# A change to a kernel

A Trainium2 kernel in Tile for eight cores. Each change is traced through the code before it is run; then its result is given, and at the end why.

## The inputs

From the reference program:

~~~python
D_MODEL = 2048
BATCH = 1
SEQ = 256
DEPTH = 1
CHUNK = 64
H_A = 8
DK_A = 128
DV_A = 128
D_A = H_A * DK_A
H_B = 8
DH_B = 128
D_B = H_B * DH_B
N_PAST_CHUNKS = 8
BAND = N_PAST_CHUNKS + 1
REL_FUTURE = CHUNK - 1
REL_PAST = 2 * CHUNK - 1
N_REL = REL_FUTURE + REL_PAST + 1
D_FF = -(-8 * D_MODEL // (3 * 256)) * 256
N_IN = 4 * D_A + 3 * D_B + 2 * D_MODEL
EPS = 1e-6
kernel_name = "hybrid_hgrn2_chunkattn_gated_block"
_drawn_inputs = setup_float32
def setup_float32(seed: int = 0) -> dict:
    key = jax.random.key(0)
    ks = jax.random.split(key, 16)
    f32 = jnp.float32
    def nrm(k, shape, scale):
        return jax.random.normal(k, shape, f32) * scale
    return {
        "x": nrm(ks[0], (BATCH, SEQ, D_MODEL), 1.0),
        "w_in": nrm(ks[1], (DEPTH, D_MODEL, N_IN), D_MODEL ** -0.5),
        "b_gate": nrm(ks[2], (DEPTH, 2 * D_MODEL), 0.02),
        "norm_mix": 1.0 + nrm(ks[3], (DEPTH, D_MODEL), 0.02),
        "norm_ffn": 1.0 + nrm(ks[4], (DEPTH, D_MODEL), 0.02),
        "hgrn_lb_logits": nrm(ks[5], (DEPTH + 1, D_A), 0.5),
        "hgrn_out_gain": 1.0 + nrm(ks[6], (DEPTH, D_A), 0.02),
        "q_gain": 1.0 + nrm(ks[7], (DEPTH, DH_B), 0.02),
        "k_gain": 1.0 + nrm(ks[8], (DEPTH, DH_B), 0.02),
        "rel_bias": nrm(ks[9], (DEPTH, H_B, N_REL), 0.1),
        "w_proj_a": nrm(ks[10], (DEPTH, D_A, D_MODEL), D_A ** -0.5),
        "w_proj_b": nrm(ks[11], (DEPTH, D_B, D_MODEL), D_B ** -0.5),
        "w_out": nrm(ks[12], (DEPTH, D_MODEL, D_MODEL), D_MODEL ** -0.5),
        "w_ffn_in": nrm(ks[13], (DEPTH, D_MODEL, 2 * D_FF), D_MODEL ** -0.5),
        "w_ffn_out": nrm(ks[14], (DEPTH, D_FF, D_MODEL), D_FF ** -0.5),
    }
def setup_float32(seed=0):
    import zlib
    import numpy as np
    out = dict(_drawn_inputs(seed))
    spreads = {}
    factors = {'b_gate': 8.0,
     'norm_mix': 5.508,
     'norm_ffn': 16.623,
     'hgrn_lb_logits': 2.881,
     'hgrn_out_gain': 7.943,
     'q_gain': 8.0,
     'k_gain': 8.0,
     'rel_bias': 24.472}
    for name, (base, spread) in spreads.items():
        noise = np.random.default_rng([zlib.crc32(name.encode()), seed]).standard_normal(out[name].shape)
        drawn = base * np.exp(spread * noise) if base else spread * noise
        out[name] = __import__('jax').numpy.asarray(drawn.astype(out[name].dtype))
    for name, factor in factors.items():
        out[name] = (out[name] * factor).astype(out[name].dtype)
    return out
def setup_inputs():
    return {k: jnp.asarray(v).astype(jnp.bfloat16) for k, v in setup_float32(0).items()}
~~~

## The kernel

This version passes the check below.

~~~python
import numpy as np
import ml_dtypes
from concourse import bass, mybir
ACT = mybir.ActivationFunctionType
OP = mybir.AluOpType
BF = mybir.dt.bfloat16
F32 = mybir.dt.float32
AX = mybir.AxisListType
GROUPS = [list(range(8))]
EIGHT = ("core_a", "core_b", "hbm")
EPS = 1e-6
D = 2048
KT = 16
FH = 704
DEPTH = 4
SYNC = mybir.DependencyInfo(mybir.DependencyClass.Sync, mybir.DependencyReason.DATA)
LEVELS = (128, 64, 32, 16, 8, 4, 2, 1)
C_ID, C_J, C_ONE, C_MASK, C_Z, C_BLK = 0, 128, 256, 384, 576, 960
def input_shard_spec():
    return {
        "norm_ffn": (None, EIGHT),
        "hgrn_lb_logits": (None, EIGHT),
        "hgrn_out_gain": (None, EIGHT),
        "rel_bias": (None, EIGHT, None),
        "w_proj_a": (None, None, EIGHT),
        "w_proj_b": (None, None, EIGHT),
        "w_out": (None, None, EIGHT),
        "w_ffn_out": (None, None, EIGHT),
    }
def _constants():
    c = np.zeros((128, 1088), np.float32)
    c[:, C_ID : C_ID + 128] = np.eye(128)
    c[:, C_J : C_J + 128] = np.eye(128)[::-1]
    c[:, C_ONE : C_ONE + 128] = 1.0
    s = (np.arange(128) % 32)[:, None]
    t = np.arange(32)[None, :]
    for j, b in enumerate((16, 8, 4, 2, 1)):
        ok = (s // (2 * b) == t // (2 * b)) & (s % (2 * b) < b) & (t % (2 * b) >= b)
        c[:, C_MASK + 32 * j : C_MASK + 32 * j + 32] = ok
    c[:, C_MASK + 160 : C_MASK + 192] = s == t
    c[:, C_Z + 128 : C_Z + 256] = np.eye(128)
    c[:, C_BLK : C_BLK + 128] = (np.arange(128)[:, None] // 32) == (np.arange(128)[None, :] // 32)
    return c.astype(ml_dtypes.bfloat16)
def kernel(tc, ins, outs):
    nc = tc.nc
    V, S, P, T, Q = nc.vector, nc.scalar, nc.gpsimd, nc.tensor, nc.sync
    out = outs[0]
    consts = nc.inline_tensor(_constants(), name="consts_tab")
    relx = nc.dram_tensor("relx", [384], BF)
    with (
        tc.sbuf_pool(name="sb", bufs=1) as sb,
        tc.psum_pool(name="psA", bufs=4) as psA,
        tc.psum_pool(name="psB", bufs=4) as psB,
    ):
        def bank(pool=psA):
            return pool.tile([128, 512], F32, name="bank", tag="bank")
        def bankb():
            return bank(psB)
        pid_q = nc.sync.partition_id()
        def tl(shape, dt, name, tag=None):
            return sb.tile(shape, dt, name=name, tag=tag or name)
        cst = tl([128, 1088], BF, "cst")
        ident = cst[:, C_ID : C_ID + 128]
        anti = cst[:, C_J : C_J + 128]
        ones = cst[:, C_ONE : C_ONE + 128]
        mask = cst[:, C_MASK : C_MASK + 192]
        blk = cst[:, C_BLK : C_BLK + 128]
        w_fq = tl([128, 2, KT, 128], BF, "w_fq", "s_fq")
        w_b = tl([128, 3, KT, 128], BF, "w_b", "s_b")
        w_ig = tl([128, 2, KT, 128], BF, "w_ig", "s_ig")
        w_g = tl([128, KT, 512], BF, "w_g", "s_g")
        w_pa = tl([128, 8, 256], BF, "w_pa")
        w_pb = tl([128, 8, 256], BF, "w_pb")
        w_o = tl([128, KT, 256], BF, "w_o")
        w_fhi = tl([128, KT, 2, 320], BF, "w_fhi")
        w_half = tl([128, KT, 2, 64], BF, "w_half", "s_half")
        w_flo = tl([128, KT, 2, 384], BF, "w_flo")
        x_own = tl([128, 2, 256], BF, "x_own")
        x_sb = tl([128, 2, D], BF, "x_sb", "s_x")
        hT = tl([128, KT, 256], BF, "hT", "s_h")
        rmix = tl([16, 128], BF, "rmix")
        rows = tl([16, 128], BF, "rows")
        gmix = tl([128, 16], F32, "gmix")
        cols = tl([128, 16], F32, "cols")
        onesf = tl([128, 256], F32, "onesf")
        V.memset(onesf[:], 1.0)
        mhalf = tl([128, 4], F32, "mhalf")
        V.memset(mhalf[:], -0.5)
        def rpow(dst, src):
            n = src.shape[-1]
            P.tensor_scalar(dst, src, EPS, None, OP.add)
            P.tensor_tensor(dst, dst, mhalf[:, 0:n], OP.pow)
        order = []
        def load(dst, src, after=None):
            i = Q.dma_start(out=dst, in_=src).ins
            for dep in ([order[-DEPTH].name] if len(order) >= DEPTH else []) + ([after.name] if after else []):
                tc.add_manual_dep(i, dep, SYNC, reason="load order")
            order.append(i)
            return i
        S.dma_start(out=cst[:, 0:128], in_=consts[:, 0:128])
        S.dma_start(out=rmix[:], in_=ins["norm_mix"][0, :].rearrange("(k p) -> k p", p=128))
        tc.keep_in_program_order(S.preload_act_table_set("exp_and_others"))
        for h in range(2):
            for c in range(2):
                Q.dma_start(out=x_sb[:, h, 1024 * c : 1024 * c + 1024], in_=ins["x"][0, 128 * h : 128 * h + 128, 1024 * c : 1024 * c + 1024])
        rel_row = tl([1, 384], BF, "rel_row")
        gain_bc = tl([128, 128], BF, "gain_bc")
        V.memset(rows[:], 0.0)
        def small_loads():
            Q.dma_start(out=rows[6:8], in_=ins["hgrn_lb_logits"][:, :])
            Q.dma_start(out=rows[0:2], in_=ins["norm_ffn"][0, :].rearrange("(k p) -> k p", p=128))
            for j in range(2):
                Q.dma_start(
                    out=rows[2 + 2 * j : 4 + 2 * j],
                    in_=ins["b_gate"][0, bass.ds(pid_q * 256 + D * j, 256)].rearrange("(k p) -> k p", p=128),
                )
            Q.dma_start(out=rows[8:9], in_=ins["q_gain"][:, :])
            Q.dma_start(out=rows[9:10], in_=ins["k_gain"][:, :])
            Q.dma_start(out=rel_row[:, 64:255], in_=ins["rel_bias"][0, :, :])
            Q.dma_start(out=gain_bc[:], in_=ins["hgrn_out_gain"][0, :].partition_broadcast(128))
            Q.dma_start(out=cst[:, 128:1088], in_=consts[:, 128:1088])
        wi = ins["w_in"][0].rearrange("(k p) n -> p k n", p=128)
        def load_heads(dst, types):
            for k in range(0, KT, 4):
                for i, ty in enumerate(types):
                    load(dst[:, i, k : k + 4], wi[:, k : k + 4, bass.ds(pid_q * 128 + 1024 * ty, 128)])
        load_heads(w_fq, (1, 0))
        small_loads()
        load_heads(w_b, (4, 5, 6))
        load_heads(w_ig, (2, 3))
        for k in range(0, KT, 4):
            for j in range(2):
                load(
                    w_g[:, k : k + 4, 256 * j : 256 * j + 256],
                    wi[:, k : k + 4, bass.ds(pid_q * 256 + 7168 + D * j, 256)],
                )
        def load_proj():
            for w, nm in ((w_pb, "w_proj_b"), (w_pa, "w_proj_a")):
                for k in range(0, 8, 4):
                    load(w[:, k : k + 4], ins[nm][0].rearrange("(k p) n -> p k n", p=128)[:, k : k + 4])
        def load_out(after):
            load(
                x_own[:],
                ins["x"][0, :, bass.ds(pid_q * 256, 256)].rearrange("(h p) n -> p h n", p=128),
                after,
            )
            for k in range(0, KT, 4):
                load(w_o[:, k : k + 4], ins["w_out"][0].rearrange("(k p) n -> p k n", p=128)[:, k : k + 4])
        wf = ins["w_ffn_in"][0].rearrange("(k p) n -> p k n", p=128)
        def load_ffn(hi, ks, after):
            t, c0, w = (w_fhi, 384, 320) if hi else (w_flo, 0, 384)
            for k in ks:
                for u in range(2):
                    load(t[:, k : k + 2, u], wf[:, k : k + 2, bass.ds(pid_q * FH + 5632 * u + c0, w)], after)
                    after = None
        load_proj()
        trow = tl([1, 128], BF, "trow")
        srow = tl([1, 128], BF, "srow")
        V.memset(trow[:], 0.0)
        V.memset(trow[:, 0:64], 1.0)
        V.memset(srow[:], 0.0)
        V.memset(srow[:, 64:128], -1e30)
        pc = bankb()
        T.matmul(pc[:, 0:16], rmix[:], ident[0:16, 0:16], start=True, stop=True)
        V.tensor_copy(gmix[:], pc[:, 0:16])
        ss = tl([128, 2], F32, "ss")
        rstd = tl([128, 2], F32, "rstd")
        junk = tl([128, D], BF, "junk", "s_E")
        for h in range(2):
            S.activation(junk[:], x_sb[:, h], ACT.Square, scale=D**-0.5, accum_out=ss[:, h : h + 1])
            rpow(rstd[:, h : h + 1], ss[:, h : h + 1])
        for h in range(2):
            for g4 in range(4):
                pt = bank()
                for j in range(4):
                    k = 4 * g4 + j
                    T.matmul(pt[:, 128 * j : 128 * j + 128], x_sb[:, h, 128 * k : 128 * k + 128], ident, start=True, stop=True)
                if (h, g4) in ((1, 1), (1, 3)):
                    for j in range(4):
                        k = 4 * g4 + j
                        S.activation(hT[:, k, 128 * h : 128 * h + 128], pt[:, 128 * j : 128 * j + 128], ACT.Copy, scale=gmix[:, k : k + 1])
                else:
                    V.tensor_tensor(
                        hT[:, 4 * g4 : 4 * g4 + 4, 128 * h : 128 * h + 128],
                        pt[:].rearrange("p (k t) -> p k t", k=4),
                        gmix[:, 4 * g4 : 4 * g4 + 4].unsqueeze(2).to_broadcast([128, 4, 128]),
                        OP.mult,
                    )
        diag = tl([128, 256], F32, "diag")
        pR = bankb()
        for h in range(2):
            w = slice(128 * h, 128 * h + 128)
            V.tensor_scalar(diag[:, w], ident, rstd[:, h : h + 1], None, OP.mult)
            T.matmul(pR[:, w], onesf[:, 0:128], diag[:, w], start=True, stop=True)
        R = tl([128, 256], F32, "R")
        S.copy(R[:], pR[:, 0:256])
        T.matmul(pc[:, 16:32], rows[:], ident[0:16, 0:16], start=True, stop=True)
        V.tensor_copy(cols[:], pc[:, 16:32])
        hbg = tl([128, 4], F32, "hbg")
        V.tensor_scalar(hbg[:], cols[:, 2:6], 0.5, None, OP.mult)
        lb = tl([128, 8], F32, "lb")
        V.tensor_tensor(lb[:, 0:1], cols[:, 7:8], cols[:, 6:7], OP.subtract)
        S.activation(lb[:, 0:1], lb[:, 0:1], ACT.Exp)
        V.tensor_scalar(lb[:, 0:1], lb[:, 0:1], 1.0, None, OP.add)
        V.reciprocal(lb[:, 1:2], lb[:, 0:1])
        V.tensor_scalar(lb[:, 2:3], lb[:, 1:2], 0.5, 0.5, OP.mult, OP.add)
        V.tensor_scalar(lb[:, 3:4], lb[:, 1:2], -0.5, 0.5, OP.mult, OP.add)
        V.tensor_scalar(lb[:, 4:5], lb[:, 1:2], -0.25, 0.25, OP.mult, OP.add)
        V.tensor_scalar(lb[:, 5:6], lb[:, 1:2], 0.25, -0.25, OP.mult, OP.add)
        c1, c2, c4, nc4 = (lb[:, i : i + 1] for i in (2, 3, 4, 5))
        qk = tl([128, 1], F32, "qk")
        V.tensor_tensor(qk[:], cols[:, 8:9], cols[:, 9:10], OP.mult)
        V.tensor_scalar(qk[:], qk[:], 128.0**-0.5, None, OP.mult)
        V.tensor_copy(rel_row[:, 0:64], rel_row[:, 64:65].to_broadcast([1, 64]))
        V.tensor_copy(rel_row[:, 255:384], rel_row[:, 254:255].to_broadcast([1, 129]))
        Q.dma_start(out=relx[:].rearrange("(o n) -> o n", o=1), in_=rel_row[:])
        G = tl([128, 256], BF, "G")
        Q.dma_start(out=G[:], in_=bass.AP(relx, 0, [[1, 128], [1, 256]]))
        pfq = [bank() for _ in range(2)]
        for k in range(KT):
            for i in range(2):
                T.matmul(pfq[i][:, 0:256], w_fq[:, i, k], hT[:, k], start=k == 0, stop=k == KT - 1)
        xfq = tl([128, 2, 256], F32, "xfq")
        th = tl([128, 2, 256], F32, "th")
        lf = tl([128, 256], F32, "lf")
        V.tensor_tensor(xfq[:, 0], pfq[0][:, 0:256], R[:], OP.mult)
        S.activation(th[:, 0], xfq[:, 0], ACT.Tanh, scale=0.5)
        tc.keep_in_program_order(S.preload_act_table_set("natural_log_exp_and_others"))
        tc.keep_in_program_order(S.activation(lf[:], th[:, 0], ACT.Ln, bias=c1, scale=c2))
        tc.keep_in_program_order(S.preload_act_table_set("exp_and_others"))
        V.tensor_tensor(xfq[:, 1], pfq[1][:, 0:256], R[:], OP.mult)
        tc.keep_in_program_order(S.activation(th[:, 1], xfq[:, 1], ACT.Tanh, scale=0.5))
        b = tl([128, 256], F32, "b")
        V.tensor_tensor_scan(b[:], onesf[:], lf[:], 0.0, OP.mult, OP.add)
        k_ = tl([128, 256], BF, "k_")
        V.tensor_scalar(k_[:], th[:, 0], nc4, c4, OP.mult, OP.add)
        q_ = tl([128, 256], BF, "q_")
        V.scalar_tensor_tensor(q_[:], th[:, 1], 1.0, xfq[:, 1], OP.add, OP.mult)
        natB = [tl([128, 3, 128], BF, f"natB{h}") for h in range(2)]
        natI = [tl([128, 2, 128], BF, f"natI{h}") for h in range(2)]
        def project(dst, w, n):
            p = [bank() for _ in range(2)]
            for k in range(KT):
                for h in range(2):
                    T.matmul(p[h][:, 0 : 128 * n], hT[:, k, 128 * h : 128 * h + 128], w[:, :, k], start=k == 0, stop=k == KT - 1)
            pv = [t[:, 0 : 128 * n].rearrange("p (a c) -> p a c", a=n) for t in p]
            S.activation(dst[0][:], pv[0], ACT.Copy, scale=rstd[:, 0:1])
            V.tensor_scalar(dst[1][:], pv[1], rstd[:, 1:2], None, OP.mult)
        d = tl([128, 8, 256], F32, "d", "s_x")
        E_ = tl([128, 8, 256], BF, "E", "s_E")
        qke = tl([128, 16, 256], BF, "qke", "s_qk")
        qe, ke = qke[:, 0:8], qke[:, 8:16]
        def sides(ap, B):
            v = ap.rearrange("p (n w) -> p n w", w=2 * B)
            return v[:, :, 0:B], v[:, :, B : 2 * B]
        for l, B in enumerate(LEVELS):
            bl, br = sides(b[:], B)
            dl, dr = sides(d[:, l], B)
            mid = bl[:, :, B - 1 : B].to_broadcast([128, 128 // B, B])
            e1 = P if B in (32, 8, 2) else V
            e2 = P if B in (16, 4) else V
            e1.tensor_tensor(dl, mid, bl, OP.subtract)
            e2.tensor_tensor(dr, br, mid, OP.subtract)
        S.activation(E_[:, 0:3], d[:, 0:3], ACT.Exp)
        S.activation(E_[:, 3:8], d[:, 3:8], ACT.Exp)
        for l, B in enumerate(LEVELS[:3]):
            el, er = sides(E_[:, l], B)
            kl, _ = sides(k_[:], B)
            _, qr = sides(q_[:], B)
            V.tensor_tensor(sides(ke[:, l], B)[0], el, kl, OP.mult)
            V.tensor_tensor(sides(qe[:, l], B)[1], er, qr, OP.mult)
        V.tensor_tensor(ke[:, 3:8], E_[:, 3:8], k_[:].unsqueeze(1).to_broadcast([128, 5, 256]), OP.mult)
        V.tensor_tensor(qe[:, 3:8], E_[:, 3:8], q_[:].unsqueeze(1).to_broadcast([128, 5, 256]), OP.mult)
        project(natB, w_b, 3)
        anchors = {}
        def attention():
            s4 = tl([128, 4], F32, "s4")
            r4 = tl([128, 4], F32, "r4")
            jk = tl([128, 128], BF, "jk")
            for i in range(2):
                for h in range(2):
                    c = 2 * i + h
                    S.activation(jk[:], natB[h][:, i], ACT.Square, scale=128**-0.5, accum_out=s4[:, c : c + 1])
            rpow(r4[:], s4[:])
            qn = tl([128, 4, 128], BF, "qn")
            pt = bankb()
            for i in range(2):
                for h in range(2):
                    c = 2 * i + h
                    V.tensor_scalar(qn[:, c], natB[h][:, i], r4[:, c : c + 1], None, OP.mult)
                    T.matmul(pt[:, 128 * c : 128 * c + 128], qn[:, c], ident, start=True, stop=True)
            qT = tl([128, 256], BF, "qT")
            kT = tl([128, 256], BF, "kT")
            V.tensor_scalar(qT[:], pt[:, 0:256], qk[:], None, OP.mult)
            S.copy(kT[:], pt[:, 256:512])
            sc = bankb()
            for h, j in ((0, 0), (1, 0), (1, 1)):
                o = sc[:, 128 * (h + j) : 128 * (h + j) + 128]
                T.matmul(o, qT[:, 128 * h : 128 * h + 128], kT[:, 128 * j : 128 * j + 128], start=True, stop=False)
                T.matmul(o, G[:, 0:128] if j == h else G[:, 128:256], anti, start=False, stop=j != h)
                if j == h:
                    T.matmul(o, trow[:], srow[:], start=False, stop=True)
            mx = tl([128, 4], F32, "mx")
            pr = tl([128, 384], BF, "pr")
            for h in range(2):
                w = slice(128 * h, 128 + 256 * h)
                m, z = mx[:, h : h + 1], mx[:, 2 + h : 3 + h]
                V.reduce_max(m, sc[:, w], axis=AX.X)
                V.tensor_scalar(m, m, -1.0, None, OP.mult)
                S.activation(pr[:, w], sc[:, w], ACT.Exp, bias=m, accum_out=z)
                V.reciprocal(z, z)
                V.tensor_scalar(pr[:, w], pr[:, w], z, None, OP.mult)
            pp = bankb()
            for c in range(3):
                T.matmul(pp[:, 128 * c : 128 * c + 128], pr[:, 128 * c : 128 * c + 128], ident, start=True, stop=True)
            pT = tl([128, 384], BF, "pT")
            S.copy(pT[:], pp[:, 0:384])
            po = bankb()
            T.matmul(po[:, 0:128], natB[0][:, 2], pT[:, 0:128], start=True, stop=True)
            T.matmul(po[:, 128:256], natB[0][:, 2], pT[:, 128:256], start=True, stop=False)
            T.matmul(po[:, 128:256], natB[1][:, 2], pT[:, 256:384], start=False, stop=True)
            ys = tl([128, 256], BF, "ysB")
            anchors["yB"] = S.activation(ys[:], po[:, 0:256], ACT.Copy, scale=0.5).ins
            return ys
        def hgrn_scores():
            sc = bankb()
            V.memset(sc[:, 0:256], 0.0)
            sd = bankb()
            T.matmul(sc[:, 256:384], ke[:, 0, 0:128], qe[:, 0, 128:256], start=True, stop=True)
            xT = tl([128, 128], BF, "xT")
            S.copy(xT[:], sc[:, 256:384])
            for h in range(2):
                t0 = 128 * h
                T.matmul(sc[0:64, t0 + 64 : t0 + 128], ke[:, 1, t0 : t0 + 64], qe[:, 1, t0 + 64 : t0 + 128], start=True, stop=True)
                for m in range(2):
                    s0 = t0 + 64 * m
                    T.matmul(sc[64 * m : 64 * m + 32, s0 + 32 : s0 + 64], ke[:, 2, s0 : s0 + 32], qe[:, 2, s0 + 32 : s0 + 64], start=True, stop=True)
            for h in range(2):
                for m in range(4):
                    w = slice(128 * h + 32 * m, 128 * h + 32 * m + 32)
                    for j in range(6):
                        kk = ke[:, 3 + j, w] if j < 5 else k_[:, w]
                        qq = qe[:, 3 + j, w] if j < 5 else q_[:, w]
                        c = 192 * h + 32 * j
                        T.matmul(sd[32 * m : 32 * m + 32, c : c + 32], kk, qq, start=True, stop=True)
            mk = tl([128, 2, 6, 32], F32, "mk")
            V.tensor_tensor(
                mk[:],
                sd[:, 0:384].rearrange("p (h j t) -> p h j t", h=2, j=6),
                mask.rearrange("p (j t) -> p j t", j=6).unsqueeze(1).to_broadcast([128, 2, 6, 32]),
                OP.mult,
            )
            red = tl([128, 2, 32], F32, "red")
            V.reduce_sum(red[:], mk[:].rearrange("p h j t -> p h t j"), axis=AX.X)
            ex = tl([128, 2, 4, 32], F32, "ex")
            for h in range(2):
                V.tensor_tensor(ex[:, h], red[:, h].unsqueeze(1).to_broadcast([128, 4, 32]), blk.rearrange("p (m t) -> p m t", m=4), OP.mult)
            sT = tl([128, 2, 128], BF, "sT")
            V.tensor_tensor(sT[:], ex[:].rearrange("p h m t -> p h (m t)"), sc[:, 0:256].rearrange("p (h t) -> p h t", h=2), OP.add)
            return xT, sT
        def hgrn_out(xT, sT):
            gg = tl([128, 2, 128], F32, "gg")
            for h in range(2):
                S.activation(gg[:, h], natI[h][:, 1], ACT.Tanh, scale=0.5)
                V.scalar_tensor_tensor(gg[:, h], gg[:, h], 1.0, natI[h][:, 1], OP.add, OP.mult)
                V.tensor_tensor(gg[:, h], gg[:, h], gain_bc[:], OP.mult)
            po = bankb()
            T.matmul(po[:, 0:128], sT[:, 0], natI[0][:, 0], start=True, stop=True)
            T.matmul(po[:, 128:256], xT[:], natI[0][:, 0], start=True, stop=False)
            T.matmul(po[:, 128:256], sT[:, 1], natI[1][:, 0], start=False, stop=True)
            so = tl([128, 4], F32, "so")
            jk = tl([128, 128], BF, "jk2")
            ya = tl([128, 2, 128], BF, "ya")
            py = bankb()
            for h in range(2):
                S.activation(jk[:], po[:, 128 * h : 128 * h + 128], ACT.Square, scale=128**-0.5, accum_out=so[:, h : h + 1])
            rpow(so[:, 2:4], so[:, 0:2])
            for h in range(2):
                V.scalar_tensor_tensor(ya[:, h], po[:, 128 * h : 128 * h + 128], so[:, 2 + h : 3 + h], gg[:, h], OP.mult, OP.mult)
                T.matmul(py[:, 128 * h : 128 * h + 128], ya[:, h], ident, start=True, stop=True)
            ys = tl([128, 256], BF, "ysA")
            anchors["yA"] = S.activation(ys[:], py[:, 0:256], ACT.Copy, scale=0.25).ins
            return ys
        eg = tl([128, 4, 256], F32, "eg")
        def gates():
            pg = [bank() for _ in range(4)]
            for k in range(KT):
                for c in range(4):
                    T.matmul(pg[c][:, 0:256], w_g[:, k, 128 * c : 128 * c + 128], hT[:, k], start=k == 0, stop=k == KT - 1)
            for c in range(4):
                xg = tl([128, 256], F32, f"xg{c}", ("xfq", "th")[c % 2])
                V.tensor_tensor(xg[:], pg[c][:, 0:256], R[:], OP.mult)
                S.activation(eg[:, c], xg[:], ACT.Tanh, bias=hbg[:, c : c + 1], scale=0.5)
        yA = tl([128, 8, 256], BF, "yA", "s_y")
        yB = tl([128, 8, 256], BF, "yB")
        mAll = [tl([128, 8, 2, 128], BF, f"mAll{h}", ("s_E", "s_x")[h]) for h in range(2)]
        gAll = tl([128, 8, 2, 256], BF, "gAll", "s_qk")
        sAll = [tl([8, 128], F32, f"sAll{h}") for h in range(2)]
        x1b = [tl([128, 2, 128], BF, f"x1b{h}") for h in range(2)]
        def proj(h):
            w = slice(128 * h, 128 * h + 128)
            pm = bank()
            for i, (wt, y) in enumerate(((w_pa, yA), (w_pb, yB))):
                for c in range(2):
                    o = pm[:, 256 * i + 128 * c : 256 * i + 128 * c + 128]
                    for k in range(8):
                        T.matmul(o, wt[:, k, 128 * c : 128 * c + 128], y[:, k, w], start=k == 0, stop=k == 7)
            m2 = tl([128, 4, 128], F32, f"m2{h}", "m2")
            V.scalar_tensor_tensor(m2[:], eg[:, :, w], 1.0, pm[:].rearrange("p (c t) -> p c t", c=4), OP.add, OP.mult)
            ms = tl([128, 2, 128], BF, f"ms{h}")
            anchors[f"m{h}"] = V.tensor_tensor(ms[:], m2[:, 0:2], m2[:, 2:4], OP.add).ins
            return ms
        w2lo = tl([128, 8, 3, 256], BF, "w2lo", "s_b")
        w2hi = tl([128, 8, 2, 256], BF, "w2hi", "s_fq")
        w2h = tl([128, 4, 256], BF, "w2h", "s_ig")
        ysB = attention()
        xT, sT = hgrn_scores()
        project(natI, w_ig, 2)
        ysA = hgrn_out(xT, sT)
        shared = [t[:] for t in (yA, yB, *mAll, *sAll)] + [gAll[:, :, :, 0:128], gAll[:, :, :, 128:256]]
        with tc.collective(replica_groups=GROUPS, shared_outs=shared, sems=8) as cc:
            sems = list(cc.sems)
            def gather(dst, src, pat="R p f -> S p R f"):
                sem = sems.pop(0)
                inc = cc.remote_dma_broadcast_einops(dst, src, remote_sem=sem, repeat=pat)
                cc.wait_inc(sem, inc, acquire=[dst])
            PAT3 = "R p c f -> S p R c f"
            gather(yB[:], ysB[:])
            gather(yA[:], ysA[:])
            load_out(anchors["yA"])
            gates()
            for h in range(2):
                ms = proj(h)
                gather(mAll[h][:], ms[:], PAT3)
            load_ffn(True, (0, 2), anchors["m1"])
            def wout(h):
                px = bank()
                for e in range(2):
                    o = px[:, 128 * e : 128 * e + 128]
                    T.matmul(o, x_own[:, h, 128 * e : 128 * e + 128], ident, start=True, stop=False)
                    for k in range(KT):
                        T.matmul(o, w_o[:, k, 128 * e : 128 * e + 128], mAll[h][:, k // 2, k % 2], start=False, stop=k == KT - 1)
                pv = px[:, 0:256].rearrange("p (c t) -> p c t", c=2)
                gx = tl([128, 2, 128], BF, f"gx{h}")
                V.tensor_scalar(gx[:, 0], pv[:, 0], cols[:, 0:1], None, OP.mult)
                anchors[f"g{h}"] = V.tensor_scalar(gx[:, 1], pv[:, 1], cols[:, 1:2], None, OP.mult).ins
                gather(gAll[:, :, :, 128 * h : 128 * h + 128], gx[:], PAT3)
                sq = tl([128, 2, 128], BF, f"sq{h}", "sq")
                S.activation(sq[:], pv, ACT.Square)
                pq = bankb()
                for e in range(2):
                    T.matmul(pq[0:1, 0:128], ones[:, 0:1], sq[:, e], start=e == 0, stop=e == 1)
                sr = tl([1, 128], F32, f"sr{h}")
                S.copy(sr[:], pq[0:1, 0:128])
                gather(sAll[h][:], sr[:], "R p f -> S (R p) f")
                V.tensor_copy(x1b[h][:], pv)
            for h in range(2):
                wout(h)
            load_ffn(True, range(4, KT, 2), anchors["g1"])
            load_ffn(False, range(0, KT, 2), None)
            w2d = ins["w_ffn_out"][0].rearrange("(r f) n -> r f n", r=8)
            for q in range(8):
                load(w2hi[:, q], w2d[q, 384:640].rearrange("(f p) n -> p f n", p=128))
            for q in range(2):
                load(w2h[64 * q : 64 * q + 64], w2d.rearrange("(a z) f n -> z f a n", z=2)[q, 640:704])
            for q in range(8):
                load(w2lo[:, q], w2d[q, 0:384].rearrange("(f p) n -> p f n", p=128))
        aHi = tl([128, 8, 2, 256], BF, "aHi", "s_h")
        aLo = tl([128, 8, 3, 256], BF, "aLo", "s_g")
        aH = tl([128, 8, 256], BF, "aH", "s_y")
        fAll = tl([128, 2, 8, 256], BF, "fAll", "s_x")
        shared2 = [aH[0:64], aHi[:], aLo[:], fAll[:, 0], fAll[:, 1]]
        with tc.collective(replica_groups=GROUPS, shared_outs=shared2, sems=5) as cc:
            sems = list(cc.sems)
            rb = tl([128, 256], F32, "rb")
            s2 = tl([128, 4], F32, "s2")
            diag2 = tl([128, 256], F32, "diag2", "diag")
            def ffn_scale():
                pb = bankb()
                for h in range(2):
                    w = slice(128 * h, 128 * h + 128)
                    pq = bankb()
                    T.matmul(pq[:, 0:1], sAll[h][:], onesf[0:8, 0:1], start=True, stop=True)
                    V.tensor_scalar(s2[:, h : h + 1], pq[:, 0:1], 1.0 / D, None, OP.mult)
                    rpow(s2[:, 2 + h : 3 + h], s2[:, h : h + 1])
                    V.tensor_scalar(diag2[:, w], ident, s2[:, 2 + h : 3 + h], None, OP.mult)
                    T.matmul(pb[:, w], onesf[:, 0:128], diag2[:, w], start=True, stop=True)
                    S.copy(rb[:, w], pb[:, w])
            def ffn_hi():
                for k in range(0, KT, 2):
                    V.tensor_copy(w_half[:, k : k + 2], w_fhi[:, k : k + 2, :, 256:320])
                pg = [[bank(), bank()], [bank(), bank()], [bankb(), None]]
                for k in range(KT):
                    for j in range(3):
                        for u in range(2):
                            if j < 2:
                                w = w_fhi[:, k, u, 128 * j : 128 * j + 128]
                            elif u == 0:
                                w = w_half[:, k].rearrange("p u c -> p (u c)")
                            else:
                                continue
                            T.matmul(pg[j][u][:, 0:256], w, gAll[:, k // 2, k % 2], start=k == 0, stop=k == KT - 1)
                return pg
            def ffn_lo(j):
                pgu = [bank(), bank()]
                for u in range(2):
                    for k in range(KT):
                        T.matmul(pgu[u][:, 0:256], w_flo[:, k, u, 128 * j : 128 * j + 128], gAll[:, k // 2, k % 2], start=k == 0, stop=k == KT - 1)
                return pgu
            def glu(dst, gv, uv, n):
                z = tl([128, 256], F32, "z")
                V.tensor_tensor(z[0:n], gv, rb[0:n], OP.mult)
                ez = tl([128, 256], F32, "ez")
                S.activation(ez[0:n], z[0:n], ACT.Tanh, scale=0.5)
                zu = tl([128, 256], F32, "zu")
                V.scalar_tensor_tensor(zu[0:n], uv, 0.5, rb[0:n], OP.mult, OP.mult)
                V.tensor_tensor(zu[0:n], zu[0:n], z[0:n], OP.mult)
                V.scalar_tensor_tensor(dst, ez[0:n], 1.0, zu[0:n], OP.add, OP.mult)
            pg = ffn_hi()
            ffn_scale()
            tH = pg[2][0]
            u5 = tl([64, 256], F32, "u5")
            S.copy(u5[:], tH[64:128, 0:256])
            actH = tl([64, 256], BF, "actH")
            glu(actH[:], tH[0:64, 0:256], u5[:], 64)
            gather(aH[0:64], actH[:])
            V.tensor_copy(aH[64:128, 0:8:2], aH[0:64, 1:8:2])
            actHi = tl([128, 2, 256], BF, "actHi")
            for j in range(2):
                glu(actHi[:, j], pg[j][0][:, 0:256], pg[j][1][:, 0:256], 128)
            gather(aHi[:], actHi[:], PAT3)
            actLo = tl([128, 3, 256], BF, "actLo")
            for j in range(3):
                t = ffn_lo(j)
                glu(actLo[:, j], t[0][:, 0:256], t[1][:, 0:256], 128)
            gather(aLo[:], actLo[:], PAT3)
            po = [bank() for _ in range(2)]
            def acc(h, a, w, first=False):
                T.matmul(po[h][:, 0:256], a[:, 128 * h : 128 * h + 128], w, start=first, stop=False)
            for h in range(2):
                for a in range(4):
                    acc(h, aH[:, 2 * a], w2h[:, a], a == 0)
                for i in range(2):
                    for r in range(8):
                        acc(h, aHi[:, r, i], w2hi[:, r, i])
            for h in range(2):
                for j in range(3):
                    for r in range(8):
                        acc(h, aLo[:, r, j], w2lo[:, r, j])
                for e in range(2):
                    T.matmul(po[h][:, 0:256], x1b[h][:, e], cst[:, C_Z + 128 - 128 * e : C_Z + 384 - 128 * e], start=False, stop=e == 1)
                f = tl([128, 256], BF, f"f{h}")
                S.copy(f[:], po[h][:, 0:256])
                gather(fAll[:, h], f[:])
                Q.dma_start(out=out[0, 128 * h : 128 * h + 128, :], in_=fAll[:, h].rearrange("p r f -> p (r f)"))
~~~

## The check

Each version is built for the chip and then run in the instruction-level simulator with its race detector on. The run must end, and the outputs must be finite and agree with the reference within bounds. A version can fail by a data race, a semaphore race, a deadlock, NaN or inf, wrong values, a read of memory that it has not written, or a refusal by the build. The simulator fills memory that was never written with NaN and refuses most reads of bytes that still belong to an earlier tile. Tile gives a tile its slot at its first write; tiles of one tag take their slots in the order in which the code first writes them, while other ready work may be reordered; a deadlock over slots is found when the kernel is built.

## Change 1, to the kernel above

~~~diff
--- before.py
+++ after.py
@@ -15,7 +15,7 @@
 DEPTH = 4
 SYNC = mybir.DependencyInfo(mybir.DependencyClass.Sync, mybir.DependencyReason.DATA)
 LEVELS = (128, 64, 32, 16, 8, 4, 2, 1)
-C_ID, C_J, C_ONE, C_MASK, C_Z, C_BLK = 0, 128, 256, 384, 576, 960
+C_ID, C_J, C_MASK, C_BLK = 0, 128, 256, 448
 def input_shard_spec():
     return {
         "norm_ffn": (None, EIGHT),
@@ -28,17 +28,15 @@
         "w_ffn_out": (None, None, EIGHT),
     }
 def _constants():
-    c = np.zeros((128, 1088), np.float32)
+    c = np.zeros((128, 576), np.float32)
     c[:, C_ID : C_ID + 128] = np.eye(128)
     c[:, C_J : C_J + 128] = np.eye(128)[::-1]
-    c[:, C_ONE : C_ONE + 128] = 1.0
     s = (np.arange(128) % 32)[:, None]
     t = np.arange(32)[None, :]
     for j, b in enumerate((16, 8, 4, 2, 1)):
         ok = (s // (2 * b) == t // (2 * b)) & (s % (2 * b) < b) & (t % (2 * b) >= b)
         c[:, C_MASK + 32 * j : C_MASK + 32 * j + 32] = ok
     c[:, C_MASK + 160 : C_MASK + 192] = s == t
-    c[:, C_Z + 128 : C_Z + 256] = np.eye(128)
     c[:, C_BLK : C_BLK + 128] = (np.arange(128)[:, None] // 32) == (np.arange(128)[None, :] // 32)
     return c.astype(ml_dtypes.bfloat16)
 def kernel(tc, ins, outs):
@@ -51,23 +49,27 @@
         tc.sbuf_pool(name="sb", bufs=1) as sb,
         tc.psum_pool(name="psA", bufs=4) as psA,
         tc.psum_pool(name="psB", bufs=4) as psB,
+        tc.manual_schedule(engines={mybir.EngineType.PE, mybir.EngineType.SP}),
     ):
         def bank(pool=psA):
             return pool.tile([128, 512], F32, name="bank", tag="bank")
         def bankb():
             return bank(psB)
         pid_q = nc.sync.partition_id()
+        pid_p = nc.gpsimd.partition_id()
         def tl(shape, dt, name, tag=None):
             return sb.tile(shape, dt, name=name, tag=tag or name)
-        cst = tl([128, 1088], BF, "cst")
+        cst = tl([128, 576], BF, "cst")
+        zid = tl([128, 384], BF, "zid")
+        ones = tl([128, 1], BF, "ones")
         ident = cst[:, C_ID : C_ID + 128]
         anti = cst[:, C_J : C_J + 128]
-        ones = cst[:, C_ONE : C_ONE + 128]
         mask = cst[:, C_MASK : C_MASK + 192]
         blk = cst[:, C_BLK : C_BLK + 128]
         w_fq = tl([128, 2, KT, 128], BF, "w_fq", "s_fq")
-        w_b = tl([128, 3, KT, 128], BF, "w_b", "s_b")
+        w_qk = tl([128, 2, KT, 128], BF, "w_qk", "s_b")
         w_ig = tl([128, 2, KT, 128], BF, "w_ig", "s_ig")
+        w_v = tl([128, 1, KT, 128], BF, "w_v")
         w_g = tl([128, KT, 512], BF, "w_g", "s_g")
         w_pa = tl([128, 8, 256], BF, "w_pa")
         w_pb = tl([128, 8, 256], BF, "w_pb")
@@ -83,7 +85,10 @@
         gmix = tl([128, 16], F32, "gmix")
         cols = tl([128, 16], F32, "cols")
         onesf = tl([128, 256], F32, "onesf")
-        V.memset(onesf[:], 1.0)
+        P.memset(onesf[:], 1.0)
+        P.memset(ones[:], 1.0)
+        P.memset(zid[:], 0.0)
+        P.tensor_copy(zid[:, 128:256], ident)
         mhalf = tl([128, 4], F32, "mhalf")
         V.memset(mhalf[:], -0.5)
         def rpow(dst, src):
@@ -107,27 +112,28 @@
         gain_bc = tl([128, 128], BF, "gain_bc")
         V.memset(rows[:], 0.0)
         def small_loads():
-            Q.dma_start(out=rows[6:8], in_=ins["hgrn_lb_logits"][:, :])
-            Q.dma_start(out=rows[0:2], in_=ins["norm_ffn"][0, :].rearrange("(k p) -> k p", p=128))
+            P.dma_start(out=rows[6:8], in_=ins["hgrn_lb_logits"][:, :])
+            P.dma_start(out=rows[0:2], in_=ins["norm_ffn"][0, :].rearrange("(k p) -> k p", p=128))
             for j in range(2):
-                Q.dma_start(
+                P.dma_start(
                     out=rows[2 + 2 * j : 4 + 2 * j],
-                    in_=ins["b_gate"][0, bass.ds(pid_q * 256 + D * j, 256)].rearrange("(k p) -> k p", p=128),
+                    in_=ins["b_gate"][0, bass.ds(pid_p * 256 + D * j, 256)].rearrange("(k p) -> k p", p=128),
                 )
-            Q.dma_start(out=rows[8:9], in_=ins["q_gain"][:, :])
-            Q.dma_start(out=rows[9:10], in_=ins["k_gain"][:, :])
-            Q.dma_start(out=rel_row[:, 64:255], in_=ins["rel_bias"][0, :, :])
-            Q.dma_start(out=gain_bc[:], in_=ins["hgrn_out_gain"][0, :].partition_broadcast(128))
-            Q.dma_start(out=cst[:, 128:1088], in_=consts[:, 128:1088])
+            P.dma_start(out=rows[8:9], in_=ins["q_gain"][:, :])
+            P.dma_start(out=rows[9:10], in_=ins["k_gain"][:, :])
+            P.dma_start(out=rel_row[:, 64:255], in_=ins["rel_bias"][0, :, :])
+            P.dma_start(out=gain_bc[:], in_=ins["hgrn_out_gain"][0, :].partition_broadcast(128))
+            P.dma_start(out=cst[:, 128:576], in_=consts[:, 128:576])
+        small_loads()
         wi = ins["w_in"][0].rearrange("(k p) n -> p k n", p=128)
         def load_heads(dst, types):
             for k in range(0, KT, 4):
                 for i, ty in enumerate(types):
                     load(dst[:, i, k : k + 4], wi[:, k : k + 4, bass.ds(pid_q * 128 + 1024 * ty, 128)])
         load_heads(w_fq, (1, 0))
-        small_loads()
-        load_heads(w_b, (4, 5, 6))
+        load_heads(w_qk, (4, 5))
         load_heads(w_ig, (2, 3))
+        load_heads(w_v, (6,))
         for k in range(0, KT, 4):
             for j in range(2):
                 load(
@@ -139,13 +145,8 @@
                 for k in range(0, 8, 4):
                     load(w[:, k : k + 4], ins[nm][0].rearrange("(k p) n -> p k n", p=128)[:, k : k + 4])
         def load_out(after):
-            load(
-                x_own[:],
-                ins["x"][0, :, bass.ds(pid_q * 256, 256)].rearrange("(h p) n -> p h n", p=128),
-                after,
-            )
             for k in range(0, KT, 4):
-                load(w_o[:, k : k + 4], ins["w_out"][0].rearrange("(k p) n -> p k n", p=128)[:, k : k + 4])
+                load(w_o[:, k : k + 4], ins["w_out"][0].rearrange("(k p) n -> p k n", p=128)[:, k : k + 4], after if k == 0 else None)
         wf = ins["w_ffn_in"][0].rearrange("(k p) n -> p k n", p=128)
         def load_ffn(hi, ks, after):
             t, c0, w = (w_fhi, 384, 320) if hi else (w_flo, 0, 384)
@@ -186,6 +187,7 @@
                         gmix[:, 4 * g4 : 4 * g4 + 4].unsqueeze(2).to_broadcast([128, 4, 128]),
                         OP.mult,
                     )
+        P.tensor_copy(x_own[:], x_sb[:, :, bass.ds(pid_p * 256, 256)])
         diag = tl([128, 256], F32, "diag")
         pR = bankb()
         for h in range(2):
@@ -213,9 +215,9 @@
         V.tensor_scalar(qk[:], qk[:], 128.0**-0.5, None, OP.mult)
         V.tensor_copy(rel_row[:, 0:64], rel_row[:, 64:65].to_broadcast([1, 64]))
         V.tensor_copy(rel_row[:, 255:384], rel_row[:, 254:255].to_broadcast([1, 129]))
-        Q.dma_start(out=relx[:].rearrange("(o n) -> o n", o=1), in_=rel_row[:])
+        P.dma_start(out=relx[:].rearrange("(o n) -> o n", o=1), in_=rel_row[:])
         G = tl([128, 256], BF, "G")
-        Q.dma_start(out=G[:], in_=bass.AP(relx, 0, [[1, 128], [1, 256]]))
+        P.dma_start(out=G[:], in_=bass.AP(relx, 0, [[1, 128], [1, 256]]))
         pfq = [bank() for _ in range(2)]
         for k in range(KT):
             for i in range(2):
@@ -236,13 +238,16 @@
         V.tensor_scalar(k_[:], th[:, 0], nc4, c4, OP.mult, OP.add)
         q_ = tl([128, 256], BF, "q_")
         V.scalar_tensor_tensor(q_[:], th[:, 1], 1.0, xfq[:, 1], OP.add, OP.mult)
-        natB = [tl([128, 3, 128], BF, f"natB{h}") for h in range(2)]
+        natB = [tl([128, 2, 128], BF, f"natB{h}") for h in range(2)]
+        natV = [tl([128, 1, 128], BF, f"natV{h}") for h in range(2)]
         natI = [tl([128, 2, 128], BF, f"natI{h}") for h in range(2)]
         def project(dst, w, n):
             p = [bank() for _ in range(2)]
             for k in range(KT):
                 for h in range(2):
                     T.matmul(p[h][:, 0 : 128 * n], hT[:, k, 128 * h : 128 * h + 128], w[:, :, k], start=k == 0, stop=k == KT - 1)
+                if k % 4 == 3 and k < KT - 1:
+                    yield
             pv = [t[:, 0 : 128 * n].rearrange("p (a c) -> p a c", a=n) for t in p]
             S.activation(dst[0][:], pv[0], ACT.Copy, scale=rstd[:, 0:1])
             V.tensor_scalar(dst[1][:], pv[1], rstd[:, 1:2], None, OP.mult)
@@ -271,8 +276,8 @@
             V.tensor_tensor(sides(qe[:, l], B)[1], er, qr, OP.mult)
         V.tensor_tensor(ke[:, 3:8], E_[:, 3:8], k_[:].unsqueeze(1).to_broadcast([128, 5, 256]), OP.mult)
         V.tensor_tensor(qe[:, 3:8], E_[:, 3:8], q_[:].unsqueeze(1).to_broadcast([128, 5, 256]), OP.mult)
-        project(natB, w_b, 3)
         anchors = {}
+        result = {}
         def attention():
             s4 = tl([128, 4], F32, "s4")
             r4 = tl([128, 4], F32, "r4")
@@ -283,6 +288,7 @@
                     S.activation(jk[:], natB[h][:, i], ACT.Square, scale=128**-0.5, accum_out=s4[:, c : c + 1])
             rpow(r4[:], s4[:])
             qn = tl([128, 4, 128], BF, "qn")
+            yield
             pt = bankb()
             for i in range(2):
                 for h in range(2):
@@ -293,6 +299,7 @@
             kT = tl([128, 256], BF, "kT")
             V.tensor_scalar(qT[:], pt[:, 0:256], qk[:], None, OP.mult)
             S.copy(kT[:], pt[:, 256:512])
+            yield
             sc = bankb()
             for h, j in ((0, 0), (1, 0), (1, 1)):
                 o = sc[:, 128 * (h + j) : 128 * (h + j) + 128]
@@ -310,18 +317,20 @@
                 S.activation(pr[:, w], sc[:, w], ACT.Exp, bias=m, accum_out=z)
                 V.reciprocal(z, z)
                 V.tensor_scalar(pr[:, w], pr[:, w], z, None, OP.mult)
+            yield
             pp = bankb()
             for c in range(3):
                 T.matmul(pp[:, 128 * c : 128 * c + 128], pr[:, 128 * c : 128 * c + 128], ident, start=True, stop=True)
             pT = tl([128, 384], BF, "pT")
             S.copy(pT[:], pp[:, 0:384])
+            yield
             po = bankb()
-            T.matmul(po[:, 0:128], natB[0][:, 2], pT[:, 0:128], start=True, stop=True)
-            T.matmul(po[:, 128:256], natB[0][:, 2], pT[:, 128:256], start=True, stop=False)
-            T.matmul(po[:, 128:256], natB[1][:, 2], pT[:, 256:384], start=False, stop=True)
+            T.matmul(po[:, 0:128], natV[0][:, 0], pT[:, 0:128], start=True, stop=True)
+            T.matmul(po[:, 128:256], natV[0][:, 0], pT[:, 128:256], start=True, stop=False)
+            T.matmul(po[:, 128:256], natV[1][:, 0], pT[:, 256:384], start=False, stop=True)
             ys = tl([128, 256], BF, "ysB")
             anchors["yB"] = S.activation(ys[:], po[:, 0:256], ACT.Copy, scale=0.5).ins
-            return ys
+            result["yB"] = ys
         def hgrn_scores():
             sc = bankb()
             V.memset(sc[:, 0:256], 0.0)
@@ -357,8 +366,9 @@
                 V.tensor_tensor(ex[:, h], red[:, h].unsqueeze(1).to_broadcast([128, 4, 32]), blk.rearrange("p (m t) -> p m t", m=4), OP.mult)
             sT = tl([128, 2, 128], BF, "sT")
             V.tensor_tensor(sT[:], ex[:].rearrange("p h m t -> p h (m t)"), sc[:, 0:256].rearrange("p (h t) -> p h t", h=2), OP.add)
-            return xT, sT
-        def hgrn_out(xT, sT):
+            result["xT"], result["sT"] = xT, sT
+        def hgrn_out():
+            xT, sT = result["xT"], result["sT"]
             gg = tl([128, 2, 128], F32, "gg")
             for h in range(2):
                 S.activation(gg[:, h], natI[h][:, 1], ACT.Tanh, scale=0.5)
@@ -375,18 +385,21 @@
             for h in range(2):
                 S.activation(jk[:], po[:, 128 * h : 128 * h + 128], ACT.Square, scale=128**-0.5, accum_out=so[:, h : h + 1])
             rpow(so[:, 2:4], so[:, 0:2])
+            yield
             for h in range(2):
                 V.scalar_tensor_tensor(ya[:, h], po[:, 128 * h : 128 * h + 128], so[:, 2 + h : 3 + h], gg[:, h], OP.mult, OP.mult)
                 T.matmul(py[:, 128 * h : 128 * h + 128], ya[:, h], ident, start=True, stop=True)
             ys = tl([128, 256], BF, "ysA")
             anchors["yA"] = S.activation(ys[:], py[:, 0:256], ACT.Copy, scale=0.25).ins
-            return ys
+            result["yA"] = ys
         eg = tl([128, 4, 256], F32, "eg")
         def gates():
             pg = [bank() for _ in range(4)]
             for k in range(KT):
                 for c in range(4):
                     T.matmul(pg[c][:, 0:256], w_g[:, k, 128 * c : 128 * c + 128], hT[:, k], start=k == 0, stop=k == KT - 1)
+                if k % 2 == 1 and k < KT - 1:
+                    yield
             for c in range(4):
                 xg = tl([128, 256], F32, f"xg{c}", ("xfq", "th")[c % 2])
                 V.tensor_tensor(xg[:], pg[c][:, 0:256], R[:], OP.mult)
@@ -413,10 +426,9 @@
         w2lo = tl([128, 8, 3, 256], BF, "w2lo", "s_b")
         w2hi = tl([128, 8, 2, 256], BF, "w2hi", "s_fq")
         w2h = tl([128, 4, 256], BF, "w2h", "s_ig")
-        ysB = attention()
-        xT, sT = hgrn_scores()
-        project(natI, w_ig, 2)
-        ysA = hgrn_out(xT, sT)
+        def run(gen, n):
+            for _ in range(n):
+                next(gen, None)
         shared = [t[:] for t in (yA, yB, *mAll, *sAll)] + [gAll[:, :, :, 0:128], gAll[:, :, :, 128:256]]
         with tc.collective(replica_groups=GROUPS, shared_outs=shared, sems=8) as cc:
             sems = list(cc.sems)
@@ -425,10 +437,26 @@
                 inc = cc.remote_dma_broadcast_einops(dst, src, remote_sem=sem, repeat=pat)
                 cc.wait_inc(sem, inc, acquire=[dst])
             PAT3 = "R p c f -> S p R c f"
-            gather(yB[:], ysB[:])
-            gather(yA[:], ysA[:])
-            load_out(anchors["yA"])
-            gates()
+            att, ga = attention(), gates()
+            pqk, ig, pv = project(natB, w_qk, 2), project(natI, w_ig, 2), project(natV, w_v, 1)
+            run(pqk, 4)
+            run(ig, 2)
+            run(att, 2)
+            hgrn_scores()
+            run(ig, 1)
+            run(att, 1)
+            run(ig, 1)
+            run(pv, 2)
+            out_a = hgrn_out()
+            run(out_a, 1)
+            run(att, 1)
+            run(pv, 2)
+            run(out_a, 1)
+            gather(yA[:], result["yA"][:])
+            run(att, 1)
+            gather(yB[:], result["yB"][:])
+            load_out(anchors["yB"])
+            run(ga, 8)
             for h in range(2):
                 ms = proj(h)
                 gather(mAll[h][:], ms[:], PAT3)
@@ -548,7 +576,7 @@
                     for r in range(8):
                         acc(h, aLo[:, r, j], w2lo[:, r, j])
                 for e in range(2):
-                    T.matmul(po[h][:, 0:256], x1b[h][:, e], cst[:, C_Z + 128 - 128 * e : C_Z + 384 - 128 * e], start=False, stop=e == 1)
+                    T.matmul(po[h][:, 0:256], x1b[h][:, e], zid[:, 128 - 128 * e : 384 - 128 * e], start=False, stop=e == 1)
                 f = tl([128, 256], BF, f"f{h}")
                 S.copy(f[:], po[h][:, 0:256])
                 gather(fAll[:, h], f[:])
~~~

### Trace

1. The diff, in order:
 - Constants: the table shrinks from 1088 to 576 columns. `C_BLK` moves to 448, and `C_ONE` and `C_Z` go.
 - Context: `tc.manual_schedule` is added for PE and SP.
 - Tiles: `pid_p`, `zid` [128,384] and `ones` [128,1] are new. `w_b` splits into `w_qk` (tag `s_b`) and `w_v` (own tag).
 - Fills: `P.memset` of `onesf`, `ones` and `zid`, then `P.tensor_copy(zid[:, 128:256], ident)`.
 - `small_loads` moves to the P queue and is called before the weight loads.
 - `x_own` becomes a P copy out of `x_sb`; the `relx` and `G` DMAs move to P.
 - `project`, `attention`, `hgrn_out` and `gates` become generators. `natV` is new.
 - The main sequence is driven by `run(...)`, with gathers in the order yA then yB.
 - The last matmul reads `zid`.

2. Table layout. Identity is 0..127, anti 128..255, mask 256..447 (five 32-wide masks plus the `s == t` block, 192 columns), blk 448..575. The width is 576, so nothing overlaps or spills. The two DMAs write `cst[:, 0:128]` and `cst[:, 128:576]`, which covers every column once. The layout closes.

3. The new operand `ident` in the fill block. Who writes those bytes before the read? `ident = cst[:, C_ID : C_ID + 128]` is columns 0..127 of `cst`. The only writer is `S.dma_start(out=cst[:, 0:128], in_=consts[:, 0:128])`.
 Order in the text after the change: `onesf = tl(...)`, `P.memset(onesf[:], 1.0)`, `P.memset(ones[:], 1.0)`, `P.memset(zid[:], 0.0)`, `P.tensor_copy(zid[:, 128:256], ident)`, `mhalf`, `V.memset(mhalf...)`, `def rpow`, `order = []`, `def load`, and only then `S.dma_start(out=cst[:, 0:128], ...)`. The copy therefore stands before the writer.

4. Could the dependency tracking still put the DMA first? Dependencies come from the access history as instructions are traced. When the copy is traced, `cst` has no access at all, so the copy has no producer to wait for. When the DMA is traced later, it finds the copy as an earlier reader and is ordered after it (write after read). So the order is fixed the wrong way round: the copy reads `cst` before any write to it, on every schedule. `cst` has not had its first write either, so it holds no slot when the copy reads it. No helper defers the line: it is a plain statement in the kernel body, not inside `def rpow` or `small_loads`. The suspicion follows through to a read of unwritten memory.

5. What would follow if the read were let through: `zid[:, 128:256]` would hold NaN fill, and `T.matmul(po[h][:, 0:256], x1b[h][:, e], zid[...])` reads it. That lies downstream of the read itself.

6. `zid` geometry. For e=0 the slice is 128:384 (identity, then zeros); for e=1 it is 0:256 (zeros, then identity). This matches the old `C_Z` slices, so only the content is at fault. `ones[:, 0:1]` is written by `P.memset(ones[:], 1.0)` and read by the norm matmul, so that closes. P writes and reads only SBUF here, which fits the Trainium skill's PSUM page: GpSimd may not touch PSUM.

7. `small_loads` on P. `V.memset(rows[:], 0.0)` stands before the call, so the row DMAs come after it and rows 10..15 stay zero. `rel_row[:, 64:255]` is written before the two V copies that read columns 64 and 254, and then `relx` and `G` follow in the text with a tracked DRAM tensor between them. `pid_p` belongs to gpsimd, the engine that issues these DMAs. These close.

8. `x_own`: `x_sb[:, :, bass.ds(pid_p * 256, 256)]` is [128,2,256], the shape of `x_own`. The last core takes 1792..2047, inside 2048. `x_sb` was loaded earlier in the text. `d` shares tag `s_x`, and its first write comes later and must wait for this copy to release the slot. P later also runs some `d` subtractions, after the copy in the text. This closes.

9. Generator counts.
 - `project` yields at k=3, 7, 11, so four `next` calls finish it. `pqk` gets 4, `ig` gets 2+1+1, `pv` gets 2+2.
 - `attention` has four yields and needs five calls: 2+1+1+1.
 - `hgrn_out` has one yield and gets two calls.
 - `gates` yields at k=1, 3, ..., 13, seven times, and gets eight calls.
 - `result["xT"]` is set by `hgrn_scores()` before the first `next(out_a)`, because a generator body starts at its first `next`. `natV` is finished by the second `run(pv, 2)`, before the last attention step reads it. All close.

10. Slots under fixed PE order. The first ten psB first writes are pc, pR, pt, hgrn `sc`, `sd`, attention `sc`, hgrn `po`, `pp`, `py`, attention `po`. With four slots, the fifth (`sd`) has a slot once pc is released, last read by the `cols` copy. Attention `sc` has one once pR, read by `S.copy(R[:], ...)`, is released too. Hgrn `po` has one once pt, read for qT and kT, is released too. `pp` has one once hgrn `sc`, read for sT, is released too. `py` has one once `sd`, read for mk, is released too. Attention `po` has one once attention `sc`, read by the Exp, is released too. Each release depends only on PE work earlier in the order.
 psA: `pqk` holds two, `ig` holds two, `pv` starts after both have been evacuated, and `gates` takes four. In the FFN, `ffn_scale()` stands before `ffn_lo`, so `rb` is there to free the four `pg` banks. No cycle appears.

11. SP order. `load_out(anchors["yB"])` waits on an ACT instruction whose inputs come from w_qk, w_ig and w_v, all loaded earlier on SP. `x_own` no longer sits on SP. The later loads wait on `m1` and `g1`, which need w_pa, w_pb and w_o, also earlier. No cycle. How the remote broadcast is issued is not in the printed lines.

12. Space. Growth is `w_v` 4096 + `zid` 768 + `ones` (padded) 32 − 1024 from `cst`, about 3.9 KB per partition; natB and natV together are unchanged. A running total of the tags comes near 200,000 bytes against about 208 KiB (212,992), more than 5 KiB clear.

13. Weighing. One fault stands, certain on every schedule: `P.tensor_copy(zid[:, 128:256], ident)` precedes the only write of `cst[:, 0:128]`. It comes among the first instructions, so little else can be met earlier in the simulator. Should the read be tolerated, NaN would be the result; should the builder object to an unplaced tile, a refusal. The direct description is a read of memory never written, and that is the forecast.

Verdict before the run: it reads memory that it has not written, or goes out of bounds (chance of passing: 4 in 100).

### Result

The version read memory that it had not written, or went out of bounds.

~~~text
concourse.bass_interp.WorkerFailure: Worker process crashed during simulation: 1 (exit code 1), 2 (exit code 1), 3 (exit code 1), 4 (exit code 1), 5 (exit code 1), 6 (exit code 1), 7 (exit code 1)
Worker 1 raised RuntimeError: Attempt to read data for sbuf tensor cst_109 (id: 6) accessed memory that's uninitialized
(The other workers' errors are in this exception's `raised`, and on stderr.)
~~~

## Trying a fix

Steps 3 and 4 found this fault. The message names `cst_109` as uninitialized: it is the operand `ident` of `P.tensor_copy(zid[:, 128:256], ident)`. A repair must trace that copy after `S.dma_start(out=cst[:, 0:128], ...)`, so that it waits for the identity columns.

~~~diff
--- before.py
+++ after.py
@@ -89,5 +89,4 @@
         P.memset(ones[:], 1.0)
         P.memset(zid[:], 0.0)
-        P.tensor_copy(zid[:, 128:256], ident)
         mhalf = tl([128, 4], F32, "mhalf")
         V.memset(mhalf[:], -0.5)
@@ -104,4 +103,5 @@
             return i
         S.dma_start(out=cst[:, 0:128], in_=consts[:, 0:128])
+        P.tensor_copy(zid[:, 128:256], ident)
         S.dma_start(out=rmix[:], in_=ins["norm_mix"][0, :].rearrange("(k p) -> k p", p=128))
         tc.keep_in_program_order(S.preload_act_table_set("exp_and_others"))
~~~

The copy now follows both the writer of `cst[:, 0:128]` and the memset of `zid`, so it gains both dependencies and the final matmuls find a filled table. No tile or slot is added. The wait on Pool cannot close a cycle, since the Activation queue loads the identity without needing Pool. The remaining risk is a second fault that the early stop hid, in the fixed PE and SP order or in the `x_own` slice. Chance of passing: 82 in 100.

The patched version passed the check.

The run confirms the patch: the copy now waits for the DMA that loads the identity, and the rest of the change passes with it. Only that dependency is new: the copy already stood after `P.memset(zid[:], 0.0)` before the patch, so it did not gain both. Nothing of the change is given up. The two edits move one statement, so neither needs proof alone. The pass does not cover a chip, on which the patched version was not run. The patch cures the fault.

## Why change 1 failed

The rule is in the code and the setting: dependencies follow the order in which the code issues accesses, and the simulator refuses most reads of unwritten bytes, this copy's among them. The kernel before the change needed no such copy: the zero-padded identity sat in the constant table at `C_Z` and was loaded by DMA before the last matmul.

A chip would be harmed too (not run): `zid` would take stale SBUF contents, and the last matmuls multiply `x1b` by it into the output.

The trace in hindsight. Steps 3 and 4 decided it. Step 11 is false in "whose inputs come from w_qk, w_ig and w_v": the yB activation reads products of `natV` and `pT`, so its data come from `w_qk` and `w_v`; `w_ig` feeds `natI`, used only for yA and standing earlier in the PE order. Recounted and sound: growth of 3872 bytes, the first ten psB tiles and the generator calls. The message settles step 13's doubt about a build refusal: the build went through and the simulator refused the read. Step 11's unprinted broadcast issue was left open; the patched version passed with those lines unchanged.

To carry over. When a change replaces a DMA-loaded constant by an on-chip copy, check that the load of the copied bytes stands before the copy in the code: a later write is ordered behind the read, not before it.
